# A change to a kernel

A Trainium2 kernel in raw Bass. Each change is traced through the code before it is run; then its result is given, and at the end why.

## The inputs

From the reference program:

~~~python
D_MODEL = 1024
BATCH = 1
SEQ = 1024
DEPTH = 2
DEC_BATCH = 8
DEC_SEQ = 1
PAST_LEN = 8192
PAGE_SIZE = 128
N_MIXERS = 2
N_S5_LAYERS = (DEPTH + 1) // 2
N_CONV_LAYERS = DEPTH // 2
S5_WIDTH = D_MODEL
S5_GROUP_CH = 16
S5_GROUPS = S5_WIDTH // S5_GROUP_CH
S5_STATE = 64
D_CONV = D_MODEL
CONV_W = 3
D_FF = 2816
ALPHA = (2.0 * DEPTH) ** 0.25
BETA = (8.0 * DEPTH) ** -0.25
LN_EPS = 1e-5
kernel_name = "hybrid_s5_shortconv_convffn_decode_step"
~~~

The reference program's inputs, by name, type and shape:

~~~text
x_prompt: float32 [1, 1024, 1024]
x_sample: float32 [8, 1, 1024]
c_prompt: float32 [1, 1024]
c_sample: float32 [8, 1024]
state_s5_re: float32 [1, 8, 64, 64]
state_s5_im: float32 [1, 8, 64, 64]
state_conv: float32 [1, 8, 2, 1024]
state_ffn: float32 [2, 8, 2, 5632]
w_ada: float32 [1024, 12288]
b_ada: float32 [12288]
s5_w_in: float32 [1, 1024, 1024]
s5_lam_re: float32 [1, 64, 64]
s5_lam_im: float32 [1, 64, 64]
s5_log_dt: float32 [1, 64]
s5_b_re: float32 [1, 64, 64, 16]
s5_b_im: float32 [1, 64, 64, 16]
s5_c_re: float32 [1, 64, 16, 64]
s5_c_im: float32 [1, 64, 16, 64]
s5_d: float32 [1, 1024]
s5_w_glu: float32 [1, 1024, 2048]
sc_w_in: float32 [1, 1024, 3072]
sc_conv_w: float32 [1, 3, 1024]
sc_w_out: float32 [1, 1024, 1024]
ffn_w_up: float32 [2, 1024, 5632]
ffn_conv_w: float32 [2, 3, 5632]
ffn_conv_b: float32 [2, 5632]
ffn_w_down: float32 [2, 2816, 1024]
ln_g: float32 [2, 2, 1024]
ln_b: float32 [2, 2, 1024]
~~~

## The kernel

This version passes the check below. Parts that the changes do not touch are left out, as marked.

~~~python
import math
from contextlib import ExitStack
import numpy as np
import concourse.bass as bass
from concourse import mybir
F32 = mybir.dt.float32
F32R = mybir.dt.float32r
I32 = mybir.dt.int32
ALU = mybir.AluOpType
ACT = mybir.ActivationFunctionType
D = 1024
KC = 8
SEQ = 1024
NS = 8
NT = SEQ + NS
TH = NT // 3
PT2 = SEQ - 2 * TH
DFF = 2816
FC = DFF // 128
G = 64
GC = 16
P = 64
NP_ = G // 2
L = 8
NCH = SEQ // L
ALPHA = 4.0 ** 0.25
EPS = 1e-5
ADA0 = 16
NADA = 96 - ADA0
U_S5, U_GLU, U_UP, U_SC = 8, 16, 4, 6
NU = U_S5 + U_GLU + 2 * (FC * 2 + FC) + 8 * 3 + 8
UP_GLU = U_S5
UP_F0 = UP_GLU + U_GLU
UP_SC = UP_F0 + 2 * FC
UP_F1 = UP_SC + 24
N_GLU = U_S5
N_F0 = N_GLU + U_GLU
N_SC = N_F0 + 3 * FC
# ... lines 39 to 42 left out
PK_WT, PK_CA, PK_BD, PK_CD, PK_ROT = 0, 1024, 2176, 2432, 2688
PK = PK_ROT + 1024
KPH = 9
def bc(ap, shape):
    return ap.to_broadcast(shape)
def trunk_kernel(nc, xT, cT, wada, bada, wstream, lam, bT, cS, dT, h0T, ident, eye16, pmask, lnp,
                 cwf, cwc, stf, stc, yT, sfin, ssm, fb, fs1, cb, cs1):
    ctx = ExitStack()
    with ctx:
        def sem(name):
            return ctx.enter_context(nc.semaphore(name))
        def sb(name, shape, dt=F32, stack=ctx):
            return stack.enter_context(nc.sbuf_tensor(name, shape, dt))
        pack_dram = nc.dram_tensor("s5_pack", (KC, 128, PK), F32, kind="Internal").ap()
        k0_dram = nc.dram_tensor("s5_k0", (KC, 128, 128), F32, kind="Internal").ap()
        HH = sb("HH", [128, KC, NT], F32R)
        HL = sb("HL", [128, KC, NT], F32R)
        RAW = sb("RAW", [128, 2, 1024])
        ew = ExitStack()
        AW = sb("AW", [128, 8, 1024], F32, ew)
        ew.close()
        WH = sb("WH", [128, 4, 1024], F32R)
        WL = sb("WL", [128, 4, 1024], F32R)
        ADA = sb("ADA", [128, 2, 1024])
        MOD = sb("MOD", [128, 96, 9])
        BADA = sb("BADA", [128, 96])
        SC = sb("SC", [128, KC, 9])
        IDN = sb("IDN", [128, 128])
        ONES = sb("ONES", [128, 128])
        ZERO = sb("ZERO", [128, 1])
        EPST = sb("EPST", [128, 1])
        LNP = sb("LNP", [128, 4, 2, KC])
        LC = sb("LC", [128, 4, KC])
        CWC = sb("CWC", [128, KC, 3])
        STC = sb("STC", [128, KC, 2, NS])
        CB = sb("CB", [128, KC, 10])
        early = ExitStack()
        UALL = sb("UALL", [128, KC, NT], F32, early)
        AP_ = sb("AP_", [128, 2, NP_, KPH], F32, early)
        RHO = sb("RHO", [128, NP_], F32, early)
        H0 = sb("H0", [128, 2, NP_, NS], F32, early)
        SSM = H0
        SFIN = sb("SFIN", [128, 2, NP_], F32, early)
        DSK = sb("DSK", [128, KC], F32, early)
        E16 = sb("E16", [128, GC], F32, early)
        PM = sb("PM", [128, 4, NS], F32, early)
        ea = ExitStack()
        PKA = sb("PKA", [128, PK], F32, ea)
        LAM = sb("LAM", [128, 3, NP_], F32, ea)
        BR = sb("BR", [128, 2, NP_, GC], F32, ea)
        CR = sb("CR", [128, 2, NP_, GC], F32, ea)
        BB = sb("BB", [128, 2, NP_, GC], F32, ea)
        AR = sb("AR", [128, 2, NP_, L], F32, ea)
        UP7 = sb("UP7", [128, 2, 7, NP_], F32, ea)
        Q = sb("Q", [128, 24, NP_], F32, ea)
        QI = sb("QI", [128, NP_], I32, ea)
        BD = sb("BD", [128, 2, 4, 2, GC], F32, ea)
        KR = sb("KR", [128, 128], F32, ea)
        TP = sb("TP", [128, 2, 4 * KPH * GC], F32, ea)
        RP = sb("RP", [128, 256], F32, ea)
        XSB = sb("XSB", [128, SEQ], F32, ea)
        XTB = sb("XTB", [128, SEQ], F32, ea)
        XS = sb("XS", [128, KC, NS], F32, ea)
        HS = sb("HS", [128, KC, NS], F32, ea)
        XIN = [UALL[:, 6, 0:SEQ], XSB[:, :]] + [UALL[:, k, 0:SEQ] for k in range(KC - 2)]
        XT = [UALL[:, 7, 0:SEQ], XTB[:, :]]
        FIRST = [UALL[:, 0:2, 0:1024], UALL[:, 2:4, 0:1024], UALL[:, 4:6, 0:1024], ADA[:, :, :],
                 PKA[:, 0:2048].rearrange("p (a n) -> p a n", a=2), AW[:, 4:6], AW[:, 6:8], AW[:, 2:4]]
        EV = [t[0:9, 512 * i:512 * (i + 1)] for t in (BB[:, :, :, :].rearrange("p a b c -> p (a b c)"),
                                                      TP[:, :, :].rearrange("p a b -> p (a b)")) for i in range(2)]
        RT = [Q[:, 8 * i:8 * (i + 1), :].rearrange("p a b -> p (a b)") for i in range(3)] + [RP[:, :]]
# ... lines 114 to 116 left out
        PKB = sb("PKB", [128, PK], F32, eb)
        UF = sb("UF", [128, L, NCH], F32, eb)
        UTOK = sb("UTOK", [128, 8, L, GC], F32, eb)
        UT = sb("UT", [128, 8, NCH], F32, eb)
        TQ = sb("TQ", [128, 4, 4, NCH], F32, eb)
        GS = sb("GS", [128, 2, 4, NCH + 1], F32, eb)
        TT = sb("TT", [128, 8, 128], F32, eb)
        UM = sb("UM", [128, 4, NS], F32, eb)
        SQ_ = sb("SQ_", [128, 8, 4 * NS], F32, eb)
        YT = UTOK[:, :, :, :].rearrange("p a b c -> p (a b c)").rearrange("p (s n) -> p s n", s=L)
        eb.close()
        early.close()
        X = sb("X", [128, KC, NT])
        eh = ExitStack()
        HBUF = sb("HBUF", [128, 2, KC, TH], F32, eh)
        HB = [HBUF[:, 0], HBUF[:, 1]]
        eh.close()
        GH = sb("GH", [128, 4, NT], F32R)
        GL = sb("GL", [128, 4, NT], F32R)
        ROWS = sb("ROWS", [128, 4, NT + 2])
        CWF = sb("CWF", [128, FC, 2, 4])
        STF = sb("STF", [128, FC * 2, 2, NS])
        FB = sb("FB", [128, FC * 2, 10])
        FSA = sb("FSA", [128, KC, NS])
        SMP = sb("SMP", [128, 2, KC, NS])
# ... lines 142 to 144 left out
        LSQ = rows_flat[:, 0:KC * TH].rearrange("p (k t) -> p k t", k=KC)
        LT = rows_flat[:, KC * TH:KC * TH + 4 * TH].rearrange("p (k t) -> p k t", k=4)
        BK = [ctx.enter_context(nc.psum_tensor(f"bank{i}", [128, 512], F32)) for i in range(8)]
# ... lines 148 to 167 left out
        s_dev = sem("down_bank_taken")
        s_h = sem("h_ready")
        s_ones = sem("masks_ready")
        s_pw = sem("power_tables_ready")
# ... lines 172 to 207 left out
        s_late = sem("late_constants_loaded")
        s_row = sem("rows_used")
        s_conv = sem("gate_conv_ready")
        s_gelu = sem("gelu_ready")
        s_prod = sem("product_ready")
        s_ghi = sem("product_hi_written")
        s_g2 = sem("hidden_chunk_ready")
        s_xr = sem("residual_ready")
        s_mean = sem("mean_done")
        s_cent = sem("centered")
        s_sq = sem("squares_ready")
        s_var = sem("variance_done")
        s_sd = sem("deviation_ready")
        s_xn = sem("normalized")
        s_hh = sem("h_half_modulated")
        s_xup = sem("alpha_x_ready")
        s_y2 = sem("output_chunk_ready")
        s_st = sem("state_loaded")
        s_out = sem("outputs_stored")
        s_fout = sem("ffn_state_stored")
        N_CST, N_CST2 = 3, 12
        block = ctx.enter_context(nc.Block())
        @block.sync
        def _(sp):
            sp.dma_start(SC[:, :, :], cT).then_inc(s_c, 16)
            for i in range(8):
                sp.dma_start(FIRST[i], wada[2 * i:2 * i + 2, :, :].rearrange("a p n -> p a n")).then_inc(s_first[i], 16)
                if i == 3:
                    for dst, src in ((BADA[:, :], bada), (IDN[:, :], ident), (LAM[:, :, :], lam)):
                        sp.dma_start(dst, src).then_inc(s_cst, 16)
            for k in range(2):
# ... lines 239 to 242 left out
            for dst, src in ((XS[:, :, :], xT[:, :, SEQ:NT]), (LNP[:, :, :, :], lnp),
# ... lines 244 to 246 left out
                sp.dma_start(dst, src).then_inc(s_cst2, 16)
            def load_unit(n, slot):
                sp.wait_ge(s_unit, n - 1)
                sp.dma_start(RAW[:, slot, :], wstream[bass.ds(n, 1), :, :].rearrange("a p n -> p (a n)"))\
                    .then_inc(s_raw[slot], 16)
            def load_ada(u, slot):
                sp.wait_ge(s_ada, u - 1)
                sp.dma_start(ADA[:, slot, :], wada[bass.ds(ADA0 + u, 1), :, :].rearrange("a p n -> p (a n)"))\
                    .then_inc(s_adain[slot], 16)
# ... lines 256 to 258 left out
            for u in range(2):
                sp.dma_start(ADA[:, u, :], wada[ADA0 + u, :, :]).then_inc(s_adain[u], 16)
            load_unit(2, 0)
            load_unit(3, 1)
            with sp.Fori(0, KC // 2) as a:
                for q in range(2):
                    j = 2 * a + q
                    load_unit(j + 4, q)
                    load_ada(j + 2, q)
                    sp.wait_ge(s_kr, j + 1)
                    sp.dma_start(k0_dram[bass.ds(j, 1), :, :].rearrange("a p n -> p (a n)"), KR[:, :]).then_inc(s_krd, 16)
# ... lines 270 to 281 left out
            def load_pack(j, at, n, s):
                sp.dma_start(PKB[:, at:at + n],
                             pack_dram[bass.ds(j, 1), :, at:at + n].rearrange("a p n -> p (a n)")).then_inc(s, 16)
            def s5_loads(j, first):
                if not first:
                    sp.wait_ge(s_e, j)
                load_pack(j, PK_WT, 1024, s_wtl)
                if not first:
                    sp.wait_ge(s_bu, j)
                load_pack(j, PK_BD, 256, s_wtl)
                if not first:
                    sp.wait_ge(s_tu, j)
                kd = k0_dram[bass.ds(j, 1), :, :].rearrange("a (g c) n -> c (a g) n", c=GC)
                for s in range(L):
                    sp.dma_start(TT[GC * s:GC * (s + 1), :, GC * s:128], kd[:, :, 0:128 - GC * s]).then_inc(s_tl, 16)
                if not first:
                    sp.wait_ge(s_g, j)
                load_pack(j, PK_ROT, 1024, s_rl)
                if not first:
                    sp.wait_ge(s_y, j)
                load_pack(j, PK_CA, 1152, s_cal)
                load_pack(j, PK_CD, 256, s_cal)
            s5_loads(0, True)
            with sp.Fori(1, KC) as j:
                s5_loads(j, False)
            sp.wait_ge(s_hl, KC)
            sp.dma_start(sfin, SFIN[:, :, :]).then_inc(s_out, 16)
            sp.dma_start(ssm, SSM[:, :, :, :]).then_inc(s_out, 16)
            sp.wait_ge(s_out, 32)
            sp.dma_start(X[:, :, :], xT).then_inc(s_xl, 16)
            sp.dma_start(CWF[:, :, :, :], cwf[0]).then_inc(s_late, 16)
            sp.dma_start(STF[:, :, :, :], stf[0]).then_inc(s_late, 16)
            with sp.Fori(0, 4) as a:
                for b in range(4):
                    load_unit(12 + 4 * a + b, b % 2)
                    load_ada(10 + 4 * a + b, b % 2)
            with sp.Fori(0, 10) as a:
                for b in range(6):
                    load_unit(28 + 6 * a + b, b % 2)
                    if b < 4:
                        load_ada(26 + 4 * a + b, b % 2)
            with sp.Fori(0, 7) as a:
                for b in range(2):
                    load_unit(88 + 2 * a + b, b)
                    load_ada(66 + 2 * a + b, b)
            with sp.Fori(51, NU // 2) as a:
                for b in range(2):
                    load_unit(2 * a + b, b)
            sp.wait_ge(s_y2, 1)
            sp.dma_start(cb, CB[:, :, :]).then_inc(s_out, 16)
            sp.dma_start(cs1, STC[:, :, 1, :]).then_inc(s_out, 16)
            sp.dma_start(fb[1], FB[:, :, :]).then_inc(s_out, 16)
            sp.dma_start(fs1[1], STF[:, :, 1, :]).then_inc(s_out, 16)
            for t in range(3):
                sp.wait_ge(s_y2, KC * (t + 1))
                sp.dma_start(yT[:, :, TH * t:TH * (t + 1)], X[:, :, TH * t:TH * (t + 1)]).then_inc(s_out, 16)
            sp.wait_ge(s_out, 16 * 9)
        @block.gpsimd
        def _(pool):
            pool.memset(ZERO[:, :], 0.0)
            pool.memset(EPST[:, :], EPS)
            pool.memset(ONES[:, :], 1.0 / D).then_inc(s_ones, 1)
            pool.drain()
            pool.wait_ge(s_adaev, 1)
            def split_unit(n, slot):
                pool.wait_ge(s_raw[slot % 2], 8 * (n - slot % 2) + 16)
                pool.tensor_tensor(WH[:, slot, :], RAW[:, slot % 2, :], bc(ZERO[:, :], [128, 1024]), ALU.add).then_inc(s_hi, 1)
                pool.wait_ge(s_hi, n + 1)
                pool.tensor_tensor(WL[:, slot, :], RAW[:, slot % 2, :], WH[:, slot, :].bitcast(F32), ALU.subtract)\
                    .then_inc(s_unit, 1)
            R = PKA[:, PK_ROT:PK_ROT + 1024].rearrange("p (a b c) -> p a b c", a=2, b=4)
            pool.memset(R[:, 0, :, 0:1], 1.0)
            pool.memset(R[:, 1, :, 0:1], 0.0)
            pool.drain()
            def rotations(j, first):
                if not first:
                    pool.wait_ge(s_pkr, 16 * j)
                for lv in range(6):
# ... lines 360 to 365 left out
                    pool.tensor_tensor(t[3], R[:, 1, :, 0:m], ur, ALU.mult)
                    pool.drain()
                    pool.tensor_tensor(R[:, 0, :, m:2 * m], t[0], t[1], ALU.subtract)
                    last = pool.tensor_tensor(R[:, 1, :, m:2 * m], t[2], t[3], ALU.add)
                    if lv < 5:
                        pool.drain()
                last.then_inc(s_rtab, 1)
            for n in range(4):
# ... lines 374 to 386 left out
            pool.memset(GS[:, :, :, 0:1], 0.0).then_inc(s_ones, 1)
            with pool.Fori(0, 3) as a:
                for b in range(4):
                    pool.wait_ge(s_up, 3 * (4 * a + b) + 3 * 9)
# ... lines 391 to 395 left out
                    def ups_(k):
                        nonlocal u
                        for _ in range(k):
                            u += 1
                            seq.append((s_up, 3 * u))
# ... lines 401 to 411 left out
            used = users()
            assert len(used) == NU
            def straight(lo, hi):
                for n in range(lo, hi):
                    pool.wait_ge(*used[n - 4])
                    split_unit(n, n % 4)
            def looped(lo, count):
                with pool.Fori(0, count) as a:
                    for q in range(12):
                        s, v = used[lo + q - 4]
                        step = 24 if s is s_up else 48
                        assert used[lo + q - 4 + 12 * (count - 1)] == (s, v + step * (count - 1))
                        pool.wait_ge(s, v + step * a)
                        split_unit(lo + q + 12 * a, (lo + q) % 4)
            def residual(li):
                for t in range(3):
                    pool.wait_ge(s_h, 3 * li + t + 1)
                    for k in range(KC):
                        xk = X[:, k, TH * t:TH * (t + 1)]
                        m = pool.tensor_scalar(xk, xk, LC[:, 2, k:k + 1], LC[:, 3, k:k + 1], ALU.mult, ALU.add)
                m.then_inc(s_xup, 1)
            straight(N_F0, N_F0 + 4)
            residual(0)
            straight(N_F0 + 4, N_F0 + 12)
            looped(N_F0 + 12, 4)
            straight(N_F0 + 60, N_SC + 4)
            residual(1)
            straight(N_SC + 4, N_F1 + 4)
            residual(2)
            straight(N_F1 + 4, N_F1 + 12)
            looped(N_F1 + 12, 4)
            straight(N_F1 + 60, NU)
        @block.tensor
        def _(pe):
            def ada_block(o, slot, count):
                pe.wait_ge(s_adain[slot], 16 * count)
                for i in range(KC):
                    m = pe.matmul(o, ADA[:, slot, 128 * i:128 * (i + 1)], SC[:, i, :], start=i == 0, stop=i == KC - 1)
                m.then_inc(s_ada, 1)
            def up_unit(n, slot, u, wait_bank=True, ada=None):
                pe.wait_ge(s_unit, n + 1)
                par = slot % 2
                for t in range(3):
                    if wait_bank:
                        pe.wait_ge(s_ev, 3 * u + t - 5)
                    if t == 2 and ada is not None:
                        ada_block(BK[3 * par + 2][:, TH:TH + 9], par, ada)
                    o = BK[3 * par + t][:, 0:TH]
                    for k in range(KC):
                        wh = WH[:, slot, 128 * k:128 * (k + 1)]
                        wl = WL[:, slot, 128 * k:128 * (k + 1)]
                        hh, hl = HH[:, k, TH * t:TH * (t + 1)], HL[:, k, TH * t:TH * (t + 1)]
                        pe.matmul(o, wh, hh, start=k == 0, stop=False)
                        pe.matmul(o, wh, hl, start=False, stop=False)
# ... lines 466 to 511 left out
            def s5_inputs(j, first=False, second=False):
                pe.wait_ge(s_uf, j + 1)
                if not first and not second:
                    pe.wait_ge(s_hl, j - 1)
                for h in range(2):
# ... lines 517 to 526 left out
                pe.wait_ge(s_utev, 2 * j + 2)
                if not first:
                    pe.wait_ge(s_rot, j)
                for q in range(4):
# ... lines 531 to 536 left out
            def s5_toeplitz(j):
                pe.wait_ge(s_tl, 128 * (j + 1))
                for g2 in range(2):
                    for q in range(4):
                        m = pe.matmul(BK[2 + g2][:, 128 * q:128 * (q + 1)], UT[:, 2 * q + g2, :], TT[:, 2 * q + g2, :],
                                      start=q == 0, stop=False, skip_group_check=True)
                m.then_inc(s_tu, 1)
                pe.wait_ge(s_um, j + 1)
                for pl in range(2):
                    m = pe.matmul(BK[6][:, 32 * pl:32 * (pl + 1)], PKB[:, PK_BD + 128 * pl:PK_BD + 128 * (pl + 1)],
                                  UM[:, :, :].rearrange("p a b -> p (a b)"), start=True, stop=True)
                m.then_inc(s_bu, 1)
            def s5_outputs(j):
# ... lines 550 to 554 left out
                for g2 in range(2):
                    rows = slice(64 * g2, 64 * (g2 + 1))
                    for q in range(4):
                        for pl in range(2):
# ... lines 559 to 572 left out
            def scan_step(j, first):
                s5_inputs(j + 1, second=first)
                s5_outputs(j)
                s5_toeplitz(j + 1)
            scan_step(0, True)
            with pe.Fori(1, KC - 1) as j:
                scan_step(j, False)
            pe.wait_ge(s_ysd, KC - 1)
            s5_outputs(KC - 1)
            pe.wait_ge(s_hl, KC)
            with pe.Fori(0, 4) as a:
                for q in range(4):
                    n = N_GLU + 4 * a + q
                    up_unit(n, q, UP_GLU + 4 * a + q, ada=(UP_GLU + q) // 2 + 1 + 2 * a)
            def down_third(slot, d, g0, t):
                for o in range(KC):
                    i = KC * t + o
                    pe.wait_ge(s_dev, d + i + 1)
                    out = BK[6 + i % 2][:, 0:TH]
                    for q in range(2):
                        sl = (slot + q) % 4
                        wh, wl = WH[:, sl, 128 * o:128 * (o + 1)], WL[:, sl, 128 * o:128 * (o + 1)]
                        gh, gl = GH[:, g0 + q, TH * t:TH * (t + 1)], GL[:, g0 + q, TH * t:TH * (t + 1)]
                        pe.matmul(out, wh, gh, start=q == 0, stop=False)
                        pe.matmul(out, wh, gl, start=False, stop=False)
                        m = pe.matmul(out, wl, gh, start=False, stop=q == 1)
                    m.then_inc(s_down, 1)
            def down_pair(n, slot, d, chunks_ready, g0):
                pe.wait_ge(s_unit, n + 2)
                pe.wait_ge(s_g2, chunks_ready)
                for t in range(3):
                    down_third(slot, d, g0, t)
            def mean(li, t, dev):
                if dev is None or t == 2:
                    pe.wait_ge(s_xr, li + 1)
                else:
                    pe.wait_ge(s_dev, dev + KC * (t + 1) + 2)
                for k in range(KC):
                    m = pe.matmul(BK[t][:, 0:TH], ONES[:, :], X[:, k, TH * t:TH * (t + 1)], start=k == 0, stop=k == KC - 1)
                m.then_inc(s_mean, 1)
            def variance(li, t):
                pe.wait_ge(s_sq, 3 * li + t + 1)
                for k in range(KC):
                    m = pe.matmul(BK[3 + t][:, 0:TH], ONES[:, :], LSQ[:, k, :], start=k == 0, stop=k == KC - 1)
                m.then_inc(s_var, 1)
            def layer_norm_sums(li, up_done, pair=None):
                dev = None
                if pair is not None:
                    n, slot, dev, chunks_ready, g0 = pair
                    pe.wait_ge(s_unit, n + 2)
                    pe.wait_ge(s_g2, chunks_ready)
                    down_third(slot, dev, g0, 0)
                    down_third(slot, dev, g0, 1)
                pe.wait_ge(s_ev, 3 * up_done)
                mean(li, 0, dev)
                if pair is not None:
                    down_third(slot, dev, g0, 2)
                mean(li, 1, dev)
                variance(li, 0)
                mean(li, 2, dev)
                variance(li, 1)
                variance(li, 2)
            def first_two(n0, u0, h_from):
                pe.wait_ge(s_unit, n0 + 2)
                for t in range(3):
                    pe.wait_ge(s_h, h_from + t)
                    for q in range(2):
                        slot = (n0 + q) % 4
                        if t == 2 and u0 < NADA:
                            ada_block(BK[3 * q + 2][:, TH:TH + 9], q, u0 // 2 + 1)
                        o = BK[3 * q + t][:, 0:TH]
                        for k in range(KC):
                            wh = WH[:, slot, 128 * k:128 * (k + 1)]
                            wl = WL[:, slot, 128 * k:128 * (k + 1)]
                            hh, hl = HH[:, k, TH * t:TH * (t + 1)], HL[:, k, TH * t:TH * (t + 1)]
                            pe.matmul(o, wh, hh, start=k == 0, stop=False)
                            pe.matmul(o, wh, hl, start=False, stop=False)
                            m = pe.matmul(o, wl, hh, start=False, stop=k == KC - 1)
                        m.then_inc(s_up, 1)
            def hidden_phase(n0, u0, d0, c0, up_n, groups, h_from):
                def ada(u, a=0):
                    return u // 2 + 1 + 4 * a if u < NADA else None
                first_two(n0, u0, h_from)
                for q in range(2, up_n):
                    up_unit(n0 + q, (n0 + q) % 4, u0 + q, ada=ada(u0 + q))
                per = up_n + 2
                if up_n == 4:
                    with pe.Fori(0, (groups - 1) // 2) as a:
                        for h in range(2):
                            for q in range(up_n):
# ... lines 663 to 687 left out
        def _(act):
# ... lines 689 to 694 left out
            for k in range(KC):
                act.wait_ge(s_xin[k], 16)
                if k >= 2:
                    act.wait_ge(s_xfree, k - 1)
                act.activation(XT[k % 2], XIN[k], ACT.Identity, bias=MOD[:, k, 0:1],
                               scale=LC[:, 0, k:k + 1]).then_inc(s_hx, 1)
            def take_mod(u, bank):
                return act.activation(MOD[:, bass.ds(ADA0 + u, 1), :].rearrange("p a b -> p (a b)"),
                                      bank[:, TH:TH + 9], ACT.Identity, bias=BADA[:, bass.ds(ADA0 + u, 1)])
            def take_u(n, par):
                for t in range(3):
                    act.wait_ge(s_up, 3 * n + t + 1)
                    if t == 2:
                        take_mod(n, BK[3 * par + 2])
                    act.activation(UALL[:, n, TH * t:TH * (t + 1)],
                                   BK[3 * par + t][:, 0:TH], ACT.Copy).then_inc(s_ev, 1)
            def take_params(j):
                if j:
                    act.wait_ge(s_pk, 16 * j)
                for pl in range(2):
                    act.wait_ge(s_wt, 2 * j + pl + 1)
                    act.activation(PKA[:, PK_WT + 512 * pl:PK_WT + 512 * (pl + 1)], BK[6 + pl][:, :], ACT.Copy)\
                        .then_inc(s_wtev, 1)
                act.wait_ge(s_bdt, j + 1)
                act.activation(PKA[:, PK_BD:PK_BD + 256], BK[7][:, 0:256], ACT.Copy).then_inc(s_bdtev, 1)
# ... lines 720 to 722 left out
            def s5_stage(j, first):
# ... lines 724 to 729 left out
                for h in range(2):
                    act.wait_ge(s_ut, 2 * j + h + 1)
                    if not first:
                        act.wait_ge(s_tu, j)
                    act.activation(UT[:, 4 * h:4 * h + 4, :].rearrange("p g n -> p (g n)"), BK[4 + h][:, :], ACT.Copy)\
                        .then_inc(s_utev, 1)
            def s5_take(j):
                act.wait_ge(s_y, j + 1)
                yv = YT.rearrange("p s (q g c) -> p g q s c", q=4, g=2)
                for g2 in range(2):
                    act.activation(yv[:, g2], BK[2 + g2][:, :].rearrange("p (q s c) -> p q s c", q=4, s=L),
                                   ACT.Gelu_apprx_tanh).then_inc(s_yt, 1)
                hv = HH[:, bass.ds(j, 1), 0:SEQ].rearrange("p a (n s) -> p (a s) n", s=L)
                act.wait_ge(s_yb, 2 * j + 2)
                act.wait_ge(s_ysd, j + 1)
# ... lines 745 to 749 left out
            s5_stage(0, True)
            with act.Fori(0, KC - 1) as j:
                s5_stage(j + 1, False)
                s5_take(j)
            s5_take(KC - 1)
            act.wait_ge(s_xl, 16)
            def glu_rows(n, first):
                if not first:
                    act.wait_ge(s_row, n)
                for vg in range(2):
                    for t in range(3):
                        act.wait_ge(s_up, 3 * UP_GLU + 6 * n + 3 * vg + t + 1)
                        m = act.activation((T0, T1)[vg][:, TH * t:TH * (t + 1)], BK[3 * vg + t][:, 0:TH],
                                           (ACT.Copy, ACT.Sigmoid)[vg])
                        if t == 2:
                            m = take_mod(UP_GLU + 2 * n + vg, BK[3 * vg + 2])
                        m.then_inc(s_ev, 1)
            glu_rows(0, True)
            with act.Fori(1, KC) as n:
                glu_rows(n, False)
            def layer_norm(li, last):
                def squares(t):
                    act.wait_ge(s_cent, 3 * li + t + 1)
                    if t:
                        act.wait_ge(s_var, 3 * li + t)
                    act.activation(LSQ, X[:, :, TH * t:TH * (t + 1)], ACT.Square).then_inc(s_sq, 1)
                def deviation(t):
                    if t:
                        act.wait_ge(s_xn, 3 * li + t)
                    act.wait_ge(s_var, 3 * li + t + 1)
                    act.activation(LT[:, 1, :], BK[3 + t][:, 0:TH], ACT.Sqrt, bias=EPST[:, :]).then_inc(s_sd, 1)
                def modulate(t):
                    act.wait_ge(s_xn, 3 * li + t + 1)
                    if t == 2 and not last:
                        act.wait_ge(s_h, 3 * li + 1)
                    for k in range(KC):
                        xk = X[:, k, TH * t:TH * (t + 1)]
                        if last:
                            act.activation(xk, xk, ACT.Identity, bias=LC[:, 3, k:k + 1], scale=LC[:, 2, k:k + 1]).then_inc(s_y2, 1)
                        else:
                            m = act.activation(HB[t % 2][:, k, :], xk, ACT.Identity, bias=LC[:, 1, k:k + 1], scale=LC[:, 0, k:k + 1])
                            if k % 4 == 3:
                                m.then_inc(s_hh, 1)
                squares(0)
                squares(1)
                deviation(0)
                modulate(0)
                squares(2)
                deviation(1)
                modulate(1)
                deviation(2)
                modulate(2)
            def ffn_rows(c, u, rows_done, first, mods):
                act.wait_ge(s_g2, rows_done)
                for vg in range(2):
                    Tr, Ur = (T0, U0) if vg == 0 else (T1, U1)
                    row = 2 * c + vg
                    cwr = CWF[:, :, :, :].rearrange("p a b c -> p (a b) c")
                    for t in range(3):
                        act.wait_ge(s_up, 3 * u + 2 * t + vg + 1 if first else 3 * (u + vg) + t + 1)
                        b = BK[3 * vg + t]
                        act.activation(Ur[:, 2 + TH * t:2 + TH * (t + 1)], b[:, 0:TH], ACT.Copy)
                        if t == 2:
# ... lines 813 to 815 left out
                        act.activation(Tr[:, TH * t:TH * (t + 1)], b[:, 0:TH], ACT.Identity,
                                       bias=cwr[:, bass.ds(row, 1), 3:4].rearrange("p a b -> p (a b)"),
                                       scale=cwr[:, bass.ds(row, 1), 2:3].rearrange("p a b -> p (a b)")).then_inc(s_ev, 1)
            def ffn_gelu(c_all, slot, c_gelu):
                act.wait_ge(s_conv, c_gelu)
                act.activation(T1, T1, ACT.Gelu_apprx_tanh).then_inc(s_gelu, 1)
                act.wait_ge(s_prod, c_all)
                act.activation(GH[:, slot, :], T0, ACT.Copy).then_inc(s_ghi, 1)
            def ffn(u0, c0, gel0):
                def one(slot, c, first=False):
                    ffn_rows(c, u0 + 2 * c, c0 + c, first, u0 < NADA)
                    ffn_gelu(c0 + c + 1, slot, gel0 + c + 1)
                for c in range(2):
                    one(c, c, first=c == 0)
                with act.Fori(0, 5) as a:
                    for h in range(4):
                        one((2 + h) % 4, 4 * a + 2 + h)
# ... lines 833 to 847 left out
            act.wait_ge(s_late, 32)
            act.wait_ge(s_h, 3)
            ffn(UP_F0, C_F0, 0)
            layer_norm(1, False)
            act.wait_ge(s_h, 6)
            act.dma_start(fb[0], FB[:, :, :]).then_inc(s_fout, 16)
            act.dma_start(fs1[0], STF[:, :, 1, :]).then_inc(s_fout, 16)
# ... lines 855 to 859 left out
            act.wait_ge(s_late, 64)
            act.wait_ge(s_h, 9)
            ffn(UP_F1, C_F1, FC)
            layer_norm(3, True)
        @block.vector
        def _(dve):
            ts, tt, stt = dve.tensor_scalar, dve.tensor_tensor, dve.scalar_tensor_tensor
            fence = dve.drain
            M, A, S_ = ALU.mult, ALU.add, ALU.subtract
            def q(i):
                return Q[:, i, :]
            MAGIC = 12582912.0
            def rounded(out, x, scale, add=0.0):
                ts(out, x, scale, add, M, A)
                fence()
                ts(out, out, MAGIC, None, A)
                fence()
                ts(out, out, MAGIC, None, S_)
                fence()
            def exact_exp(out, x, n, r, p):
# ... lines 880 to 900 left out
            def cmul(o, a, b, t, conj=False):
                tt(t[0], a[0], b[0], M)
                tt(t[1], a[1], b[1], M)
                tt(t[2], a[0], b[1], M)
                tt(t[3], a[1], b[0], M)
                fence()
                tt(o[0], t[0], t[1], S_)
                tt(o[1], t[2], t[3], A)
                fence()
            dve.wait_ge(s_cst, 16 * N_CST)
            LR, LI, LD = LAM[:, 0, :], LAM[:, 1, :], LAM[:, 2, :]
# ... lines 912 to 939 left out
            fence()
            tt(q(13), q(13), q(15), S_)
            tt(q(14), q(14), q(16), S_)
            fence()
            tmp4 = [q(i) for i in range(20, 24)]
# ... lines 945 to 973 left out
            fence()
            dve.tensor_copy(HH[:, :, SEQ:NT], HS[:, :, :])
            fence()
            tt(HL[:, :, SEQ:NT], HS[:, :, :], HH[:, :, SEQ:NT].bitcast(F32), S_)
            for k in range(KC):
                dve.wait_ge(s_hx, k + 1)
                dve.tensor_copy(HH[:, k, 0:SEQ], XT[k % 2])
                fence()
                tt(HL[:, k, 0:SEQ], XT[k % 2], HH[:, k, 0:SEQ].bitcast(F32), S_).then_inc(s_xfree, 1)
            ts(q(0), ap(0, 1), -1.0, None, A)
            tt(q(1), LR, LR, M)
# ... lines 985 to 991 left out
            fence()
            dve.reciprocal(q(1), q(1))
            tt(q(2), q(7), q(3), A)
            tt(q(4), q(8), q(5), S_)
# ... lines 996 to 1012 left out
            def s5_params(j, first):
# ... lines 1014 to 1032 left out
                CA = [PKA[:, PK_CA + 576 * pl:PK_CA + 576 * (pl + 1)].rearrange("p (a b c) -> p a b c", a=4, b=KPH)
                      for pl in range(2)]
                fence()
                if not first:
                    dve.wait_ge(s_pk, 16 * j)
                    dve.wait_ge(s_k0, j)
# ... lines 1039 to 1041 left out
                fence()
                tt(CA[0], t[0], t[1], S_)
                fence()
                tt(t[0], av9(0), cv9(1), M)
                tt(t[1], av9(1), cv9(0), M)
                fence()
                tf = [TP[:, i, :] for i in range(2)]
                stt(PKA[:, PK_CA + 576:PK_CA + 1152], tf[0], -1.0, tf[1], M, S_)
                CD = PKA[:, PK_CD:PK_CD + 256].rearrange("p (x a b c) -> p x a b c", x=2, a=4, b=2)
                for g2 in range(2):
                    rows = slice(64 * g2, 64 * (g2 + 1))
                    for pl in range(2):
                        dve.tensor_copy(BD[rows, pl, :, g2, :], BB[rows, pl, prs, :])
                        last = ts(CD[rows, pl, :, g2, :], CR[rows, pl, prs, :], 1.0 - 2 * pl, None, M)
                last.then_inc(s_bd, 1)
                dve.wait_ge(s_k0, j + 1)
                if not first:
                    dve.wait_ge(s_krd, 16 * j)
                dve.tensor_copy(KR[:, GC:128], BK[6][:, GC:128])
                stt(KR[:, 0:GC], E16[:, :], DSK[:, bass.ds(j, 1)], BK[6][:, 0:GC], M, A).then_inc(s_kr, 1)
                R = PKA[:, PK_ROT:PK_ROT + 1024].rearrange("p (a b c) -> p a b c", a=2, b=4)
# ... lines 1063 to 1069 left out
                fence()
                tt(R[:, 0, :, 64:128], t[0], t[1], S_)
                tt(R[:, 1, :, 64:128], t[2], t[3], A).then_inc(s_rot6, 1)
            s5_params(0, True)
            with dve.Fori(1, KC) as j:
                s5_params(j, False)
            def masked_u(j, first):
                if not first:
                    dve.wait_ge(s_bu, j)
                tt(UM[:, :, :], PM[:, :, :], bc(UALL[:, bass.ds(j, 1), SEQ:NT], [128, 4, NS]), M).then_inc(s_um, 1)
            def s5_states(j, first):
                dve.wait_ge(s_e, j + 1)
                dve.wait_ge(s_rl, 16 * (j + 1))
                RC = PKB[:, PK_ROT:PK_ROT + 512].rearrange("p (a b) -> p a b", a=4)
                RS = PKB[:, PK_ROT + 512:PK_ROT + 1024].rearrange("p (a b) -> p a b", a=4)
                ER, EI = (BK[i][:, :].rearrange("p (a b) -> p a b", a=4) for i in range(2))
# ... lines 1086 to 1091 left out
                tt(v[0], v[0], v[1], A)
                tt(v[2], v[2], v[3], S_)
                fence()
                for p in range(4):
# ... lines 1096 to 1099 left out
            def s5_states_out(j, first):
                RC = PKB[:, PK_ROT:PK_ROT + 512].rearrange("p (a b) -> p a b", a=4)
                RS = PKB[:, PK_ROT + 512:PK_ROT + 1024].rearrange("p (a b) -> p a b", a=4)
# ... lines 1103 to 1105 left out
                fence()
                if not first:
                    dve.wait_ge(s_y, j)
                tt(GS[:, 0, :, 1:NCH + 1], v[0], v[2], S_)
                fence()
                tt(v[0], v[1], RS, M)
# ... lines 1112 to 1124 left out
                dve.tensor_copy(SFIN[:, :, prs], GS[:, :, :, NCH])
                tt(w[0], w[0], w[1], S_)
                tt(w[2], w[2], w[3], A)
                fence()
                tt(SSM[:, 0, prs, :], BK[6][:, 0:32].rearrange("p (a b) -> p a b", a=4), w[0], A)
                tt(SSM[:, 1, prs, :], BK[6][:, 32:64].rearrange("p (a b) -> p a b", a=4), w[2], A).then_inc(s_g, 1)
            def s5_split(j):
# ... lines 1132 to 1138 left out
                stt(SQ_[:, 6, 0:8], us, DSK[:, bass.ds(j, 1)], SQ_[:, 5, 0:8], M, A).then_inc(s_ysd, 1)
                lv = HL[:, bass.ds(j, 1), 0:SEQ].rearrange("p a (n s) -> p (a s) n", s=L)
                hv = HH[:, bass.ds(j, 1), 0:SEQ].rearrange("p a (n s) -> p (a s) n", s=L).bitcast(F32)
                for h in range(2):
                    dve.wait_ge(s_hhy, 2 * j + h + 1)
                    tt(lv[:, 4 * h:4 * h + 4, :], BK[4 + h][:, :].rearrange("p (s n) -> p s n", s=4), hv[:, 4 * h:4 * h + 4, :], S_)
                dve.wait_ge(s_ysg, j + 1)
                hs = HH[:, bass.ds(j, 1), SEQ:NT].rearrange("p a b -> p (a b)")
                ls = HL[:, bass.ds(j, 1), SEQ:NT].rearrange("p a b -> p (a b)")
                dve.tensor_copy(hs, SQ_[:, 6, 8:16])
                fence()
                tt(ls, SQ_[:, 6, 8:16], hs.bitcast(F32), S_).then_inc(s_hl, 1)
            dve.wait_ge(s_ones, 3)
            masked_u(0, True)
# ... lines 1153 to 1155 left out
            def scan_step(j, more):
                s5_states(j, False)
                s5_split(j - 1)
                s5_states_out(j, False)
                if more:
                    masked_u(j + 1, False)
            with dve.Fori(1, KC - 1) as j:
                scan_step(j, True)
            scan_step(KC - 1, False)
            s5_split(KC - 1)
            dve.wait_ge(s_xl, 16)
            with dve.Fori(0, KC) as n:
                xn = X[:, bass.ds(n, 1), :].rearrange("p a b -> p (a b)")
                gm = MOD[:, bass.ds(16 + n, 1), :].rearrange("p a b -> p (a b)")
# ... lines 1170 to 1179 left out
            def ln_constants(li, last):
                g, b = LNP[:, li, 0, :], LNP[:, li, 1, :]
                al = 1.0 if last else ALPHA
                fence()
                ts(LC[:, 2, :], g, al, None, M)
                ts(LC[:, 3, :], b, al, None, M)
                if not last:
                    sh, sc = (MOD[:, 8 * (3 * li + 3) + 8 * i:8 * (3 * li + 3) + 8 * (i + 1), 0] for i in range(2))
                    stt(LC[:, 0, :], sc, 1.0, g, A, M)
                    stt(LC[:, 1, :], sc, 1.0, b, A, M)
                    fence()
                    tt(LC[:, 1, :], LC[:, 1, :], sh, A)
                fence()
            def take_third(d, gsec, t):
                w = TH if t < 2 else PT2
                for o in range(KC):
                    i = KC * t + o
                    b = BK[6 + i % 2]
                    dve.wait_ge(s_down, d + i + 1)
                    if t == 2:
                        tt(FSA[:, o, :], FSA[:, o, :], b[:, PT2:TH], A)
                    xo = X[:, o, TH * t:TH * t + w]
                    stt(xo, b[:, 0:w], MOD[:, gsec + o, 0:1], xo, M, A).then_inc(s_dev, 1)
            def take_down(d, gsec):
                for t in range(3):
                    take_third(d, gsec, t)
            def end_down(gsec):
                fence()
                tt(FSA[:, :, :], FSA[:, :, :], MOD[:, gsec:gsec + 8, 1:9], M)
                fence()
                tt(X[:, :, SEQ:NT], X[:, :, SEQ:NT], FSA[:, :, :], A)
                fence()
                dve.memset(FSA[:, :, :], 0.0).then_inc(s_xr, 1)
            def layer_norm(li, last, d=None, gsec=None):
                cols = [slice(TH * t, TH * (t + 1)) for t in range(3)]
                def center(t):
                    dve.wait_ge(s_mean, 3 * li + t + 1)
                    tt(X[:, :, cols[t]], X[:, :, cols[t]], bc(BK[t][:, 0:TH].unsqueeze(1), [128, KC, TH]), S_).then_inc(s_cent, 1)
                def scale(t):
                    dve.wait_ge(s_sd, 3 * li + t + 1)
                    dve.reciprocal(LT[:, 2, :], LT[:, 1, :])
                    fence()
                    stt(LT[:, 3, :], LT[:, 2, :], -0.5, LT[:, 2, :], M, M)
                    fence()
                    stt(LT[:, 3, :], BK[3 + t][:, 0:TH], EPS, LT[:, 3, :], A, M)
                    fence()
                    stt(LT[:, 2, :], LT[:, 3, :], 1.5, LT[:, 2, :], A, M)
                    fence()
                    tt(X[:, :, cols[t]], X[:, :, cols[t]], bc(LT[:, 2:3, :], [128, KC, TH]), M).then_inc(s_xn, 1)
                def split(t):
                    hb = HB[t % 2]
                    if t == 2:
                        xs = X[:, :, SEQ:NT]
                        gb = [bc(LNP[:, li, i, :].unsqueeze(2), [128, KC, NS]) for i in range(2)]
                        o = 8 * (3 * li + 3)
                        fence()
                        tt(SMP[:, 0], xs, gb[0], M)
                        fence()
                        tt(SMP[:, 0], SMP[:, 0], gb[1], A)
                        fence()
                        stt(SMP[:, 1], MOD[:, o + 8:o + 16, 1:9], 1.0, SMP[:, 0], A, M)
                        fence()
                        dve.wait_ge(s_hh, 2 * (3 * li + t) + 2)
                        tt(hb[:, :, PT2:TH], SMP[:, 1], MOD[:, o:o + 8, 1:9], A)
                        fence()
                    for h in range(2):
                        dve.wait_ge(s_hh, 2 * (3 * li + t) + h + 1)
                        dve.tensor_copy(HH[:, 4 * h:4 * h + 4, cols[t]], hb[:, 4 * h:4 * h + 4, :])
                    fence()
                    if t == 2:
                        dve.memset(U0[:, 0:2], 0.0)
                        dve.memset(U1[:, 0:2], 0.0)
                    tt(HL[:, :, cols[t]], hb, HH[:, :, cols[t]].bitcast(F32), S_).then_inc(s_h, 1)
                if d is not None:
                    take_third(d, gsec, 0)
                    take_third(d, gsec, 1)
                center(0)
                if d is not None:
                    take_third(d, gsec, 2)
                    end_down(gsec)
                center(1)
                ln_constants(li, last)
                scale(0)
                center(2)
                if not last:
                    split(0)
                scale(1)
                scale(2)
                if not last:
                    split(1)
                    split(2)
            def hidden_split(c_all, slot):
                dve.wait_ge(s_ghi, c_all)
                tt(GL[:, slot, :], T0, GH[:, slot, :].bitcast(F32), S_).then_inc(s_g2, 1)
            def ffn_work(cc, u0, c0, gel0, slot):
                cwr = CWF[:, :, :, :].rearrange("p a b c -> p (a b) c")
                for vg in range(2):
                    Tr, Ur = (T0, U0) if vg == 0 else (T1, U1)
                    row = 2 * cc + vg
# ... lines 1279 to 1290 left out
            def ffn(u0, c0, d0, gel0, gsec, xup):
                for c in range(2):
                    ffn_work(c, u0, c0, gel0, c)
                dve.wait_ge(s_xup, xup)
                with dve.Fori(0, 5) as a:
                    for h in range(2):
                        ffn_work(4 * a + 2 + 2 * h, u0, c0, gel0, (2 + 2 * h) % 4)
                        if h == 0:
                            dve.wait_ge(s_ev, 3 * (u0 + 8) + 24 * a)
                        take_down(d0 + 48 * a + 24 * h, gsec)
                        ffn_work(4 * a + 3 + 2 * h, u0, c0, gel0, (3 + 2 * h) % 4)
# ... lines 1302 to 1334 left out
def _features(a):
    a = np.moveaxis(a, -1, 0)
    return np.ascontiguousarray(np.moveaxis(a.reshape((-1, 128) + a.shape[1:]), 0, 1))
def _up_units(w):
    return w.reshape(KC, 128, -1, 128).transpose(2, 1, 0, 3).reshape(-1, 128, 1024)
def _down_units(w):
    return w.reshape(-1, 128, 1024)
def _phase(ups, downs, up_n):
    groups = len(downs) // 2
    ups = ups.reshape(groups, up_n, 128, 1024)
    downs = downs.reshape(groups, 2, 128, 1024)
    parts = [ups[0]]
    for i in range(1, groups):
        parts += [ups[i], downs[i - 1]]
    return parts + [downs[-1]]
def _pairs(a):
    a = a.reshape((NP_, 2, P) + a.shape[2:])
    return np.moveaxis(a, 0, 2).reshape((128, NP_) + a.shape[3:])
def kernel(**inputs):
    import concourse.bacc as bacc
    from concourse.bass_utils import run_bass_kernel_spmd
    v = {k: np.asarray(a) for k, a in inputs.items()}
# ... lines 1357 to 1392 left out
    for name, a in ins.items():
        arrays[f"in_{name}"] = np.ascontiguousarray(a)
        args[name] = nc.dram_tensor(f"in_{name}", a.shape, F32, kind="ExternalInput").ap()
    for name, shape in outs.items():
        args[name] = nc.dram_tensor(f"out_{name}", shape, F32, kind="ExternalOutput").ap()
# ... lines 1398 to 1400 left out
    def tokens(a):
        return a.transpose(2, 1, 0).reshape(a.shape[2], -1)
    def groups(a):
        a = a.reshape((2, P) + a.shape[1:])
        return np.moveaxis(a, 2, 0).reshape((G, P) + a.shape[3:])
    def rows(a):
        a = a.reshape(128, FC, 2, -1)
        return a.transpose(3, 2, 1, 0).reshape(a.shape[3], 2 * DFF)
# ... lines 1409 to 1423 left out
~~~

## The check

Each version is built for the chip and then run in the instruction-level simulator with its race detector on. The run must end, and the outputs must be finite and agree with the reference within bounds. A version can fail by a data race, a semaphore race, a deadlock, NaN or inf, wrong values, a read of memory that it has not written, or a refusal by the build. The simulator fills memory that was never written with NaN and refuses most reads of bytes that still belong to an earlier tile.

## Change 1, to the kernel above

~~~diff
--- before.py
+++ after.py
@@ -10,6 +10,7 @@
 ACT = mybir.ActivationFunctionType
 D = 1024
 KC = 8
+KD = 5
 SEQ = 1024
 NS = 8
 NT = SEQ + NS
@@ -220,6 +221,8 @@
         s_sd = sem("deviation_ready")
         s_xn = sem("normalized")
         s_hh = sem("h_half_modulated")
+        s_hhi = sem("h_hi_ready")
+        s_hlo = sem("h_lo_by_pool_ready")
         s_xup = sem("alpha_x_ready")
         s_y2 = sem("output_chunk_ready")
         s_st = sem("state_loaded")
@@ -425,7 +428,12 @@
                         split_unit(lo + q + 12 * a, (lo + q) % 4)
             def residual(li):
                 for t in range(3):
-                    pool.wait_ge(s_h, 3 * li + t + 1)
+                    c = slice(TH * t, TH * (t + 1))
+                    pool.wait_ge(s_hhi, 3 * li + t + 1)
+                    pool.tensor_tensor(HL[:, KD:KC, c], HB[t % 2][:, KD:KC], HH[:, KD:KC, c].bitcast(F32), ALU.subtract)\
+                        .then_inc(s_hlo, 1)
+                    if t == 2:
+                        pool.wait_ge(s_h, 3 * li + 3)
                     for k in range(KC):
                         xk = X[:, k, TH * t:TH * (t + 1)]
                         m = pool.tensor_scalar(xk, xk, LC[:, 2, k:k + 1], LC[:, 3, k:k + 1], ALU.mult, ALU.add)
@@ -628,14 +636,18 @@
                 if pair is not None:
                     down_third(slot, dev, g0, 2)
                 mean(li, 1, dev)
+                if pair is None:
+                    mean(li, 2, dev)
                 variance(li, 0)
-                mean(li, 2, dev)
+                if pair is not None:
+                    mean(li, 2, dev)
                 variance(li, 1)
                 variance(li, 2)
             def first_two(n0, u0, h_from):
                 pe.wait_ge(s_unit, n0 + 2)
                 for t in range(3):
                     pe.wait_ge(s_h, h_from + t)
+                    pe.wait_ge(s_hlo, h_from + t)
                     for q in range(2):
                         slot = (n0 + q) % 4
                         if t == 2 and u0 < NADA:
@@ -777,11 +789,14 @@
                     if t:
                         act.wait_ge(s_xn, 3 * li + t)
                     act.wait_ge(s_var, 3 * li + t + 1)
-                    act.activation(LT[:, 1, :], BK[3 + t][:, 0:TH], ACT.Sqrt, bias=EPST[:, :]).then_inc(s_sd, 1)
+                    act.activation(LT[:, 1, :], BK[3 + t][:, 0:TH], ACT.Ln, bias=EPST[:, :])
+                    act.drain()
+                    act.activation(LT[:, 2, :], LT[:, 1, :], ACT.Exp, scale=-0.5).then_inc(s_sd, 1)
                 def modulate(t):
                     act.wait_ge(s_xn, 3 * li + t + 1)
                     if t == 2 and not last:
                         act.wait_ge(s_h, 3 * li + 1)
+                        act.wait_ge(s_hlo, 3 * li + 1)
                     for k in range(KC):
                         xk = X[:, k, TH * t:TH * (t + 1)]
                         if last:
@@ -792,9 +807,12 @@
                                 m.then_inc(s_hh, 1)
                 squares(0)
                 squares(1)
+                if not li:
+                    squares(2)
                 deviation(0)
                 modulate(0)
-                squares(2)
+                if li:
+                    squares(2)
                 deviation(1)
                 modulate(1)
                 deviation(2)
@@ -1217,8 +1235,6 @@
                     tt(X[:, :, cols[t]], X[:, :, cols[t]], bc(BK[t][:, 0:TH].unsqueeze(1), [128, KC, TH]), S_).then_inc(s_cent, 1)
                 def scale(t):
                     dve.wait_ge(s_sd, 3 * li + t + 1)
-                    dve.reciprocal(LT[:, 2, :], LT[:, 1, :])
-                    fence()
                     stt(LT[:, 3, :], LT[:, 2, :], -0.5, LT[:, 2, :], M, M)
                     fence()
                     stt(LT[:, 3, :], BK[3 + t][:, 0:TH], EPS, LT[:, 3, :], A, M)
@@ -1244,12 +1260,13 @@
                         fence()
                     for h in range(2):
                         dve.wait_ge(s_hh, 2 * (3 * li + t) + h + 1)
-                        dve.tensor_copy(HH[:, 4 * h:4 * h + 4, cols[t]], hb[:, 4 * h:4 * h + 4, :])
+                        m = dve.tensor_copy(HH[:, 4 * h:4 * h + 4, cols[t]], hb[:, 4 * h:4 * h + 4, :])
+                    m.then_inc(s_hhi, 1)
                     fence()
                     if t == 2:
                         dve.memset(U0[:, 0:2], 0.0)
                         dve.memset(U1[:, 0:2], 0.0)
-                    tt(HL[:, :, cols[t]], hb, HH[:, :, cols[t]].bitcast(F32), S_).then_inc(s_h, 1)
+                    tt(HL[:, 0:KD, cols[t]], hb[:, 0:KD], HH[:, 0:KD, cols[t]].bitcast(F32), S_).then_inc(s_h, 1)
                 if d is not None:
                     take_third(d, gsec, 0)
                     take_third(d, gsec, 1)
@@ -1259,8 +1276,11 @@
                     end_down(gsec)
                 center(1)
                 ln_constants(li, last)
+                if d is None:
+                    center(2)
                 scale(0)
-                center(2)
+                if d is not None:
+                    center(2)
                 if not last:
                     split(0)
                 scale(1)
~~~

### Trace

1. The hunks, in order:
- `KD = 5` is a split point over the 8 feature chunks.
- Two semaphores are added, `s_hhi` and `s_hlo`.
- `residual(li)` on gpsimd now waits on `s_hhi`, writes `HL[:, KD:KC, c]` from `HB[t % 2]` and `HH`, increments `s_hlo`, and waits on `s_h` only at t = 2.
- `layer_norm_sums` moves `mean(li, 2, dev)` ahead of `variance(li, 0)` when `pair is None`.
- `first_two` gains a wait on `s_hlo`.
- `deviation` replaces Sqrt by Ln, drain and Exp, writing `LT[:, 1]` and `LT[:, 2]`.
- `modulate` at t = 2 gains `act.wait_ge(s_hlo, 3 * li + 1)`.
- `squares(2)` moves earlier when `li` is 0.
- `scale` loses its reciprocal and a fence.
- `split` increments `s_hhi` on the second copy, and vector's `HL` write shrinks to chunks 0 to 4.
- `center(2)` moves earlier when `d is None`.

2. Operands of the new gpsimd instruction. `HB` and `HH` are in SBUF, the output `HL` is F32R, and `HH` is bitcast to F32, the form `split_unit` uses for `WH`. No PSUM is involved, so the Trainium skill's rule that GpSimd cannot touch PSUM is kept. Chunks 5 to 7 go to gpsimd and 0 to 4 to vector: 3 + 5 = 8, with no gap or overlap.

3. Does gpsimd read finished `HH` and `HB`? `m.then_inc(s_hhi, 1)` sits on the copy of chunks 4 to 7, which covers 5 to 7. Vector has by then waited on `s_hh` for both halves, so `HB` is complete. At t = 2 the sample columns `hb[:, :, PT2:TH]` are written and fenced before the copy. The `X` update by gpsimd follows `s_hhi`, hence scalar's reads of that third, and vector's read of `xs` precedes it behind fences. Closed.

4. Can `HB` be overwritten under gpsimd's read? t = 2 reuses `HB[0]`, and `modulate` waits `s_hlo >= 3*li+1`, which is the t = 0 read. After `eh.close()`, `GH` and `GL` may take the same bytes. Scalar's `GH` writes in `ffn` come after its wait on `s_up` for t = 2, and tensor reaches that matmul only after its `s_hlo` wait for t = 2. The value of `h_from` is passed in hidden lines; with 3*li+1 this closes.

5. The reordered first layer norm. Tensor runs mean 0, 1, 2, variance 0, 1, 2. Scalar's `squares(2)` needs `s_cent` 3 and `s_var` 2. Vector issues center 0, 1, 2 before `scale(0)`, so `s_cent` reaches 3 without `s_sd`. `s_var` 2 needs `s_sq` 2, already given by `squares(1)`. No cycle, provided `d is None`, `pair is None` and li = 0 coincide; those calls are left out.

6. The new deviation. Ln writes `LT[:, 1]`, `act.drain()` separates it from Exp, and Exp of -0.5 times the log gives the inverse root in `LT[:, 2]`, which `scale` reads after `s_sd`. The next write waits on `s_xn`. The Newton step in `scale` remains, so the approximation error shrinks. Closed.

7. The new waits make other engines depend on gpsimd reaching `residual(li)`. What must gpsimd finish first? N_GLU = 8, N_F0 = 24, N_SC = 24 + 66 = 90. Before `residual(0)`, `straight(24, 28)` splits units 24 to 27. On sync, the loop `load_unit(12 + 4 * a + b, ...)`, `load_ada(10 + 4 * a + b, ...)` ends with unit 26, ADA 24 (wait `s_ada` >= 23), then unit 27 and ADA 25. ADA blocks are done by the up unit of the same index, and the GLU owns 8 to 23. `s_ada` 23 therefore arrives within the GLU, before layer norm 0. `residual(0)` is reached.

8. Before `residual(1)`: `straight(N_F0 + 60, N_SC + 4)` is units 84 to 93. Splitting 93 (slot 1) needs `s_raw[1] >= 8*(93-1)+16 = 752`, that is 47 loads of odd units 1 to 93, so unit 93 itself must be loaded. Sync issues in program order from `load_unit(88 + 2 * a + b, b)`, `load_ada(66 + 2 * a + b, b)`:
- a = 0: unit 88, ADA 66 (`s_ada` >= 65), unit 89, ADA 67 (>= 66).
- a = 1: unit 90, ADA 68 (>= 67), unit 91, ADA 69 (>= 68).
- a = 2: unit 92, ADA 70 (`s_ada` >= 69), and only then unit 93.

9. Who gives `s_ada` 69? UP_F0 = 24 and UP_SC = 24 + 44 = 68, so the first FFN owns blocks 24 to 67, bringing `s_ada` to 68. The 69th increment is block 68, the first short-conv up unit, in `first_two` with u0 = 68 < NADA = 80: `if t == 2 and u0 < NADA: ada_block(...)`, q = 0. That is consistent with `load_ada` freeing a slot two blocks later (`s_ada, u - 1`).

10. Can tensor reach that block? In `first_two`, before t = 2, it executes `pe.wait_ge(s_h, h_from + t)` and `pe.wait_ge(s_hlo, h_from + t)`. After `residual(0)` `s_hlo` is 3, and the next increment is in `residual(1)`, queued behind the split of unit 93. Even leaving the exact `h_from` aside, scalar's `modulate(2)` of li = 1 waits `s_hlo >= 4`. That blocks its last `s_hh`, so vector's `split(2)` cannot raise `s_h` to 6.

11. Did the earlier code have the same ring? There, `first_two` needed `s_unit >= n0 + 2 = 92` (units 90 and 91 split) and `s_h`, which vector raised without gpsimd's residual. Tensor then ran block 68, `s_ada` became 69, and sync went on to unit 93. The added `s_hlo` waits are what join the ends.

12. Could another path release it? The ring is: gpsimd waits for raw unit 93; sync waits for `s_ada` 69; tensor waits for `s_hlo` 4 (or the t = 2 values); `s_hlo` 4 comes only from gpsimd's `residual(1)`. Each engine executes its waits in order and no other printed line increments `s_hlo`. The hidden part of `hidden_phase` follows the `first_two` call, and earlier hidden up units cannot be block 68. The ring holds on every schedule.

13. Weighing: the data accesses of steps 3 to 6 close, and layer norm 0 gets through. Layer norm 1 should stop with gpsimd, sync, tensor and scalar waiting on each other. No earlier fault was found, so the forecast is a deadlock.

Verdict before the run: it deadlocks (chance of passing: 4 in 100).

### Result

The version deadlocked.

~~~text
DeadlockException: Deadlock detected!
simulate(): machine quiescent with 61 timeline(s) still parked — deadlock:
  core 0 I-10557: parked on SemWait { wait: SyncWait { sync_type: semaphore, id: 192, ant_name: Some("h_lo_by_pool_ready"), wait_mode: sem_ge_imm, wait_value: Some(4), wait_reg: None }, receive_overhead_ns: 8 }
  core 0 I-12892: parked on SemWait { wait: SyncWait { sync_type: semaphore, id: 190, ant_name: Some("h_half_modulated"), wait_mode: sem_ge_imm, wait_value: Some(12), wait_reg: None }, receive_overhead_ns: 7 }
  core 0 I-1327: parked on SemWait { wait: SyncWait { sync_type: semaphore, id: 130, ant_name: Some("raw_unit_loaded1"), wait_mode: sem_ge_imm, wait_value: Some(752), wait_reg: None }, receive_overhead_ns: 35 }
[cut]
~~~

## Trying a fix

Steps 8 to 12 found this ring: `h_lo_by_pool_ready` parked at 4, `h_half_modulated` at 12 and `raw_unit_loaded1` at 752 are its scalar, vector and gpsimd waits; the message is then cut. The repair must run `residual(1)` before gpsimd asks for unit 93.

~~~diff
--- before.py
+++ after.py
@@ -443,7 +443,7 @@
             straight(N_F0 + 4, N_F0 + 12)
             looped(N_F0 + 12, 4)
-            straight(N_F0 + 60, N_SC + 4)
+            straight(N_F0 + 60, N_SC + 3)
             residual(1)
-            straight(N_SC + 4, N_F1 + 4)
+            straight(N_SC + 3, N_F1 + 4)
             residual(2)
             straight(N_F1 + 4, N_F1 + 12)
~~~

Unit 92 is loaded before ADA 70, and `first_two` needs only units 90 and 91, so nothing before `residual(1)` depends on its result. `s_hlo` reaches 6, block 68 gives `s_ada` 69, and unit 93 follows. `residual(2)` stands behind unit 125, whose load has no ADA wait beside it. All units stay split once and in order. The remaining risk is a race or second ring in the later norms, where `h_from` and the calls are hidden. Chance of passing: 84 in 100.

The patched version passed the check.

The run confirms that splitting unit 93 after `residual(1)` breaks the ring; it was not run on a chip. The patch cures the fault and gives up that split's place ahead of the residual. "The repair must run `residual(1)`" first is too strong: sync could issue unit 93 before ADA 70. The wait for 4 may also be tensor's in `first_two`, if the left-out `h_from` is 4. Scalar's and vector's waits are consequences, not links. The number 125 rests on `N_F1`, whose line is left out; `NU` less the 66 units of the second FFN gives 122 for it.

## Why change 1 failed

The rule is in the code: each engine takes its waits in program order, and a cycle of such waits never ends. The Trainium skill's page on debugging hangs lists unsatisfiable semaphore waits as a cause, so a chip would hang too (not run). Before the change `s_h` came from vector without gpsimd's residual, so tensor reached block 68.

The trace in hindsight. The forecast was right, by the right cause. Steps 8 to 10 decided it.

The result settles that layer norm 0 got through, since the parked values 4 and 12 belong to li = 1. The pass of the patched version bears out the ring, and shows no second fault behind it in the later layer norms.

Steps 4, 5 and 10 leaned on left-out call arguments (`h_from`, `d`, `pair`). The ring holds for any `h_from` of 2 or more, because `s_hlo` stays at 3 and tensor waits for `h_from + 2` before block 68. Step 10's fallback does not leave `h_from` aside: holding `s_h` below 6 stops tensor only if `h_from` is at least 4. Step 13 counts scalar among engines that wait on each other, but the ring of step 12 has no link through scalar: it only waits on gpsimd.

To carry over. When work that other engines wait for is moved onto an engine that also consumes a prefetch stream, list what that engine must finish first, and follow the loader's program order to see whether any earlier load waits on those same engines.
